# A change to a kernel

A Trainium2 kernel in Tile for eight cores. Each change is traced through the code before it is run; then its result is given, and at the end why.

## The inputs

From the reference program:

~~~python
D_MODEL = 1024
BATCH = 1
SEQ = 256
DEPTH = 2
CONV_DIM = 512
CONV_WIDTH = 31
SB_HEADS = 8
SB_HEAD_DIM = 64
SB_DIM = SB_HEADS * SB_HEAD_DIM
SB_BLOCK = 128
GLA_HEADS = 4
GLA_DK = 128
GLA_DV = 128
GLA_KDIM = GLA_HEADS * GLA_DK
GLA_VDIM = GLA_HEADS * GLA_DV
GLA_GATE_RANK = 16
GLA_GATE_TAU = 16.0
GLA_CHUNK = 64
N_BRANCH = 3
IN_SIZES = (2 * CONV_DIM, 3 * SB_DIM, GLA_KDIM, GLA_KDIM, GLA_VDIM, GLA_VDIM, GLA_GATE_RANK, N_BRANCH * D_MODEL)
IN_COLS = 2 * CONV_DIM + 3 * SB_DIM + 2 * GLA_KDIM + 2 * GLA_VDIM + GLA_GATE_RANK + N_BRANCH * D_MODEL
D_FF = 2816
N_EXPERTS = 8
TOP_K = 2
D_FF_EXPERT = 3584
N_ADA = 6
EPS = 1e-6
kernel_name = 'hybrid_gated_conv_stickbreak_gla_moe'
_drawn_inputs = setup_float32
def setup_float32(seed: int = 0) -> dict:
    key = jax.random.key(0)
    ks = iter(jax.random.split(key, 40))
    def nrm(shape, scale):
        return jax.random.normal(next(ks), shape, jnp.float32) * scale
    def gain(shape):
        return 1.0 + nrm(shape, 0.02)
    L = DEPTH
    ND = (DEPTH + 1) // 2
    NM = DEPTH // 2
    return {
        'x': nrm((BATCH, SEQ, D_MODEL), 1.0),
        'c': nrm((BATCH, D_MODEL), 1.0),
        'ada_w': nrm((L, D_MODEL, N_ADA * D_MODEL), 0.5 * D_MODEL ** -0.5),
        'ada_b': nrm((L, N_ADA * D_MODEL), 0.02),
        'mix_pre_g': gain((L, D_MODEL)),
        'mix_post_g': gain((L, D_MODEL)),
        'ffn_pre_g': gain((L, D_MODEL)),
        'ffn_post_g': gain((L, D_MODEL)),
        'w_in': nrm((L, D_MODEL, IN_COLS), D_MODEL ** -0.5),
        'gla_a2': nrm((L, GLA_GATE_RANK, GLA_KDIM), GLA_GATE_RANK ** -0.5),
        'gla_a_b': nrm((L, GLA_KDIM), 0.02),
        'conv_dw': nrm((L, CONV_WIDTH, CONV_DIM), CONV_WIDTH ** -0.5),
        'conv_dw_b': nrm((L, CONV_DIM), 0.02),
        'conv_ln_g': gain((L, CONV_DIM)),
        'conv_ln_b': nrm((L, CONV_DIM), 0.02),
        'gla_norm_g': gain((L, GLA_VDIM)),
        'w_conv_out': nrm((L, CONV_DIM, D_MODEL), CONV_DIM ** -0.5),
        'w_sb_out': nrm((L, SB_DIM, D_MODEL), SB_DIM ** -0.5),
        'w_gla_out': nrm((L, GLA_VDIM, D_MODEL), GLA_VDIM ** -0.5),
        'w_o': nrm((L, D_MODEL, D_MODEL), D_MODEL ** -0.5),
        'ffn_w_gate': nrm((ND, D_MODEL, D_FF), D_MODEL ** -0.5),
        'ffn_w_up': nrm((ND, D_MODEL, D_FF), D_MODEL ** -0.5),
        'ffn_w_down': nrm((ND, D_FF, D_MODEL), D_FF ** -0.5),
        'router_w': nrm((NM, D_MODEL, N_EXPERTS), D_MODEL ** -0.5),
        'moe_w_gate': nrm((NM, N_EXPERTS, D_MODEL, D_FF_EXPERT), D_MODEL ** -0.5),
        'moe_w_up': nrm((NM, N_EXPERTS, D_MODEL, D_FF_EXPERT), D_MODEL ** -0.5),
        'moe_w_down': nrm((NM, N_EXPERTS, D_FF_EXPERT, D_MODEL), D_FF_EXPERT ** -0.5),
    }
def setup_float32(seed=0):
    import zlib
    import numpy as np
    out = dict(_drawn_inputs(seed))
    spreads = {}
    factors = {'mix_post_g': 2.83,
     'ffn_post_g': 4.062,
     'gla_a_b': 8.0,
     'conv_dw_b': 4.358,
     'conv_ln_g': 3.386,
     'gla_norm_g': 8.0}
    for name, (base, spread) in spreads.items():
        noise = np.random.default_rng([zlib.crc32(name.encode()), seed]).standard_normal(out[name].shape)
        drawn = base * np.exp(spread * noise) if base else spread * noise
        out[name] = __import__('jax').numpy.asarray(drawn.astype(out[name].dtype))
    for name, factor in factors.items():
        out[name] = (out[name] * factor).astype(out[name].dtype)
    return out
def setup_inputs():
    return {k: jnp.asarray(v).astype(jnp.bfloat16) for k, v in setup_float32(0).items()}
~~~

## The kernel

This version passes the check below. Parts that the changes do not touch are left out, as marked.

~~~python
from concourse import mybir
import concourse.bass as bass
F32 = mybir.dt.float32
BF = mybir.dt.bfloat16
H16 = mybir.dt.float16
AF = mybir.ActivationFunctionType
OP = mybir.AluOpType
AXL = mybir.AxisListType
AX = ("core_a", "core_b", "hbm")
HD = ("core_a", "core_b")
G8 = [list(range(8))]
EPS = 1e-6
def input_shard_spec():
    return {
        "ada_w": (None, None, AX),
        "ada_b": (None, AX),
        "gla_a2": (None, None, HD),
        "gla_a_b": (None, HD),
        "conv_dw": (None, None, AX),
        "conv_dw_b": (None, AX),
        "conv_ln_g": (None, AX),
        "conv_ln_b": (None, AX),
# ... lines 23 to 33 left out
    }
def bc_mid(ap, n):
    p, f = ap.shape
    return ap.unsqueeze(1).broadcast_to([p, n, f])
def bc_last(ap, n):
    p, f = ap.shape
    return ap.unsqueeze(2).broadcast_to([p, f, n])
def kernel(tc, ins, outs):
    nc = tc.nc
    V, A, P, PE = nc.vector, nc.scalar, nc.gpsimd, nc.tensor
    out = outs[0]
    pid = nc.partition_id()
# ... lines 46 to 52 left out
    wk = wk_cm.__enter__()
    def ps(name, dt=F32, w=512):
        return psp.tile([128, w], dt, name=name, tag="bank")
    def dyn(w, base, width, stride):
        return w[:, bass.ds(pid * stride + base, width)].rearrange("(k p) f -> p k f", p=128)
    phase = [None, []]
    dep = mybir.DependencyInfo(mybir.DependencyClass.NoSync, mybir.DependencyReason.DATA)
    def ACT(o, i, f, **kw):
        r = A.activation(o, i, f, **kw)
        if f in (AF.Exp, AF.Ln, AF.Tanh) and phase[0] is not None:
            tc.add_manual_dep(r.ins, phase[0].ins.name, dep, reason="table phase")
            phase[1].append(r)
        return r
    def set_phase(nm):
        p = A.preload_act_table_set(nm)
        for r in phase[1]:
            tc.add_manual_dep(p.ins, r.ins.name, dep, reason="table phase")
        phase[0], phase[1] = p, []
    def sigmoid(o, x):
        V.tensor_scalar_max(o, x, -80.0)
        ACT(o, o, AF.Exp, scale=-1.0)
        ACT(o, o, AF.Ln, bias=1.0)
        ACT(o, o, AF.Exp, scale=-1.0)
    def sig_mul(o, e, x):
        V.tensor_scalar_add(e, e, 1.0)
        V.reciprocal(e, e)
        V.tensor_tensor(o, x, e, OP.mult)
    def rsqrt(o, i, eps, scale=1.0):
        ACT(o, i, AF.Ln, bias=eps, scale=scale)
        ACT(o, o, AF.Exp, scale=-0.5)
    set_phase("natural_log_exp_and_others")
    zer = cst.tile([8, 512], H16, name="zer")
    V.memset(zer[:], 0.0)
    epst = cst.tile([128, 3], F32, name="epst")
    for i, v in enumerate((EPS, 1024 * EPS, 128 * EPS)):
        V.memset(epst[:, i:i + 1], v)
    onesf = cst.tile([128, 128], F32, name="onesf")
    V.memset(onesf[:], 1.0)
    negones = wk.tile([128, 128], F32, name="negones", tag="t1k", bufs=14)
    V.memset(negones[:], -1.0)
    idf = cst.tile([128, 128], F32, name="idf")
    P.affine_select(out=idf[:], in_=onesf[:], pattern=[[-1, 128]], compare_op=OP.is_equal, fill=0.0, base=0, channel_multiplier=1)
    idb = cst.tile([128, 128], BF, name="idb")
    V.tensor_copy(idb[:], idf[:])
    idh = cst.tile([128, 128], H16, name="idh")
    V.tensor_copy(idh[:], idf[:])
    msk = cst.tile([128, 128], F32, name="msk")
    P.affine_select(out=msk[:], in_=onesf[:], pattern=[[1, 128]], compare_op=OP.is_gt, fill=0.0, base=0, channel_multiplier=-1)
    mneg = cst.tile([128, 128], BF, name="mneg")
    V.tensor_scalar(mneg[:], msk[:], 30000.0, -30000.0, OP.mult, OP.add)
    nu = cst.tile([128, 128], F32, name="nu")
    P.affine_select(out=nu[:], in_=negones[:], pattern=[[-1, 128]], compare_op=OP.is_ge, fill=0.0, base=0, channel_multiplier=1)
    nuh = cst.tile([128, 128], H16, name="nuh")
    V.tensor_copy(nuh[:], nu[:])
    noh = cst.tile([128, 128], H16, name="noh")
    V.memset(noh[:], -1.0)
    mg = cst.tile([128, 128], F32, name="mg")
    P.affine_select(out=mg[:], in_=onesf[:], pattern=[[1, 128]], compare_op=OP.is_ge, fill=0.0, base=0, channel_multiplier=-1)
    P.memset(mg[0:64, 64:128], 0.0)
    smk = cst.tile([128, 256], F32, name="smk")
    V.memset(smk[:], 1.0)
    V.memset(smk[:].rearrange("p (n c) -> p n c", n=4)[:, :, 0:1], 0.0)
    sel = cst.tile([128, 2], F32, name="sel")
# ... lines 116 to 118 left out
    sel8 = cst.tile([128, 8, 2], F32, name="sel8")
# ... lines 120 to 122 left out
    selt = cst.tile([16, 128], F32, name="selt")
    V.tensor_copy(selt[:], pst[0:16, 0:128])
    ioi = cst.tile([128, 129], mybir.dt.int32, name="ioi")
    P.iota(ioi[:, 0:128], pattern=[[1, 128]], base=1, channel_multiplier=0)
    P.iota(ioi[:, 128:129], pattern=[[0, 1]], base=1, channel_multiplier=1)
    iof = cst.tile([128, 2, 128], H16, name="iof")
    V.tensor_copy(iof[:, 0, :], ioi[:, 0:128])
    V.tensor_scalar_add(iof[:, 1, :], iof[:, 0, :], 128.0)
    iop = cst.tile([128, 4], F32, name="iop")
# ... lines 132 to 134 left out
    onesh = cst.tile([8, 128], H16, name="onesh")
    V.memset(onesh[:], 1.0)
    rowsA = cst.tile([20, 128], BF, name="rowsA")
    nc.sync.dma_start(out=rowsA[0:8, :], in_=ins["c"].rearrange("o (k p) -> (o k) p", p=128))
    nc.scalar.dma_start(out=rowsA[8:20, :], in_=ins["ada_b"].rearrange("l (k p) -> (l k) p", p=128))
    xt = wk.tile([128, 2, 1024], BF, name="xt", tag="pt")
    for j in range(2):
        nc.sync.dma_start(out=xt[:, j, :], in_=ins["x"][0, 128 * j:128 * j + 128, :])
    rows = cst.tile([64, 128], BF, name="rows")
    for i, n in enumerate(["mix_pre_g", "mix_post_g", "ffn_pre_g", "ffn_post_g"]):
        P.dma_start(out=rows[16 * i:16 * i + 16, :], in_=ins[n].rearrange("l (k p) -> (l k) p", p=128))
    rows2 = cst.tile([72, 128], BF, name="rows2")
    P.dma_start(out=rows2[0:62, 0:64], in_=ins["conv_dw"].rearrange("l j c -> (l j) c"))
    for i, n in enumerate(["conv_dw_b", "conv_ln_g", "conv_ln_b", "gla_norm_g"]):
        P.dma_start(out=rows2[62 + 2 * i:64 + 2 * i, 0:64], in_=ins[n][:, :])
    rows3 = cst.tile([2, 128], BF, name="rows3")
    P.dma_start(out=rows3[:], in_=ins["gla_a_b"][:, :])
    a2b = cst.tile([16, 2, 128], BF, name="a2b")
    P.dma_start(out=a2b[:], in_=ins["gla_a2"].rearrange("l r c -> r l c"))
    xo = wk.tile([32, 1024], BF, name="xo", tag="pr")
    nc.scalar.dma_start(out=xo[:], in_=ins["x"][0][bass.ds(pid * 32, 32), :])
    rwb = cst.tile([128, 8, 8], BF, name="rwb")
    P.dma_start(out=rwb[:], in_=ins["router_w"][0].rearrange("(k p) e -> p k e", p=128))
# ... lines 158 to 160 left out
    def LD(out, in_):
        r = nc.sync.dma_start(out=out, in_=in_)
        if gate[0] is not None:
            tc.add_manual_dep(r.ins, gate[0].ins.name, sync_dep, reason="load window")
        if phase[0] is not None:
            if len(flight) >= depth[0]:
                tc.add_manual_dep(r.ins, flight[-depth[0]].ins.name, sync_dep, reason="few loads in flight")
            flight.append(r)
        return r
    def block(kind):
        if kind == "a":
            return wp.tile([128, 7168], BF, name="blka", tag="blka", bufs=5)
        return wp.tile([128, 5120], BF, name="blkb", tag="blkb", bufs=4)
    def part(b, o, *dims):
        n = 1
        for q in dims:
            n *= q
        v = b[:, o:o + n]
        if len(dims) == 2:
            return v.rearrange("p (a f) -> p a f", a=dims[0])
        return v.rearrange("p (a c f) -> p a c f", a=dims[0], c=dims[1])
    def load_ada(l):
        adaw[l] = part(block("a"), 0, 8, 768)
        src = ins["ada_w"][l].rearrange("(k p) f -> p k f", p=128)
        for h in range(2):
            LD(adaw[l][:, 4 * h:4 * h + 4, :], src[:, 4 * h:4 * h + 4, :])
    W = [dict(), dict()]
    def load_mixer(l):
# ... lines 189 to 193 left out
        def mk(nm, shape):
            if nm in ("wlr", "wo"):
                return wp.tile(shape, BF, name=nm, tag=nm, bufs=1)
            n = 1
            for q in shape[1:]:
                n *= q
            w = "b" if nm in ("wgt", "wco", "wsg") else "a"
            d["n" + w] += n
            return part(d[w], d["n" + w] - n, *shape[1:])
# ... lines 203 to 225 left out
    def load_outs(l):
        d = W[l]
        d["co"] = d["mk"]("wco", [128, 8, 128])
        src = ins["w_conv_out"][l].rearrange("(r c) f -> c r f", c=64)
        LD(d["co"][0:64], src)
        LD(d["co"][64:128], src)
        d["sg"] = d["mk"]("wsg", [128, 8, 128])
        LD(d["sg"][0:64], ins["w_sb_out"][l].rearrange("(r c) f -> c r f", c=64))
        LD(d["sg"][64:128], ins["w_gla_out"][l].rearrange("(r c) f -> c r f", c=64))
        d["o"] = d["mk"]("wo", [128, 8, 128])
        LD(d["o"][:], ins["w_o"][l].rearrange("(k p) f -> p k f", p=128))
    def load_ffn():
        d = W[0]
        fa, fb = block("a"), block("b")
        for n in ("gate", "up"):
            d[n] = part(fa, 2816 * (n == "up"), 8, 352)
            LD(d[n][:], ins["ffn_w_" + n][0].rearrange("(k p) f -> p k f", p=128))
        d["down"] = part(fb, 0, 3, 1024)
        wd = ins["ffn_w_down"][0]
        LD(d["down"][:, 0:2, :], wd[0:256].rearrange("(k p) f -> p k f", p=128))
        LD(d["down"][0:96, 2, :], wd[256:352])
    MOE = []
    def load_gu(e, b=None):
        gu = part(block("a") if b is None else b, 0, 8, 896)
        sg = ins["moe_w_gate"][0, e].rearrange("(k p) f -> p k f", p=128)
        su = ins["moe_w_up"][0, e].rearrange("(k p) f -> p k f", p=128)
        for h in range(2):
            ks = slice(4 * h, 4 * h + 4)
            LD(gu[:, ks, 0:448], sg[:, ks, :])
            LD(gu[:, ks, 448:512], su[:, ks, 384:448])
            LD(gu[:, ks, 512:896], su[:, ks, 0:384])
        GU[e] = gu
    def load_dn(e):
        dn = part(block("b"), 0, 4, 1024)
        wd = ins["moe_w_down"][0, e]
        LD(dn[:, 0:2, :], wd[0:256].rearrange("(k p) f -> p k f", p=128))
        LD(dn[:, 2, :], wd[256:384])
        LD(dn[:, 3, :], wd[320:448])
        DN[e] = dn
    GU, DN = [None] * 8, [None] * 8
# ... lines 266 to 268 left out
    vec = cst.tile([128, 84], F32, name="vec")
# ... lines 270 to 273 left out
    ce = cst.tile([128, 8], F32, name="ce")
    ACT(ce[:], cT, AF.Exp, scale=-1.0)
    cond = cst.tile([128, 8], F32, name="cond")
    sig_mul(cond[:], ce[:], cT)
    chl = cst.tile([128, 8, 2], H16, name="chl")
# ... lines 279 to 282 left out
    V.tensor_copy(vec[:, 0:64], prt1[:, 0:64])
    def gather(ev, mine, pattern, kind="repeat"):
        with tc.collective(replica_groups=G8, shared_outs=[ev], sems=1) as cc:
            (r,) = cc.sems
            inc = cc.remote_dma_broadcast_einops(ev, mine, remote_sem=r, **{kind: pattern})
            cc.wait_inc(r, inc, acquire=[ev])
    a2f = cst.tile([16, 2, 128], F32, name="a2f")
    def late_vectors():
        def after(r):
            tc.add_manual_dep(r.ins, ADA0[0].ins.name, dep, reason="behind the first ada")
# ... lines 293 to 297 left out
        vec2 = cst.tile([128, 72], F32, name="vec2")
        V.tensor_copy(vec2[:], prt2[:, 0:72])
        nvec2 = cst.tile([128, 72], F32, name="nvec2")
        V.tensor_scalar_mul(nvec2[:], vec2[:], -1.0)
        gng = cst.tile([128, 2], F32, name="gng")
# ... lines 303 to 305 left out
    MOD = [None, None]
    def ada(l):
# ... lines 308 to 311 left out
        m0 = wk.tile([128, 6], F32, name=f"m0_{l}")
        V.reduce_sum(m0[:], pm[:, 0:12].rearrange("p (j t) -> p j t", t=2), axis=AXL.X)
        ADA0.append(V.tensor_add(m0[:], m0[:], vec[:, 72 + 6 * l:78 + 6 * l]))
        mod = cst.tile([128, 8, 6], F32, name=f"mod{l}")
# ... lines 316 to 321 left out
        for nm, sc, gi in (("am", 8, 0), ("af", 32, 2)):
            t = cst.tile([128, 8], F32, name=f"{nm}{l}")
            V.scalar_tensor_tensor(t[:], m[:, sc:sc + 8], 1.0, g(gi), OP.add, OP.mult)
            d[nm] = t[:]
            t2 = cst.tile([128, 8], F32, name=f"{nm}x{l}")
            V.tensor_scalar_mul(t2[:], t[:], 32.0)
            d[nm + "32"] = t2[:]
        for nm, sc, gi in (("gm", 16, 1), ("gf", 40, 3)):
            t = cst.tile([128, 8], F32, name=f"{nm}{l}")
            V.scalar_tensor_tensor(t[:], m[:, sc:sc + 8], 32.0, g(gi), OP.mult, OP.mult)
            d[nm] = t[:]
        MOD[l] = d
    ss = wk.tile([128, 2], F32, name="ss")
    xn = wk.tile([128, 2, 1024], F32, name="xn", tag="big")
    for j in range(2):
        ACT(xn[:, j, :], xt[:, j, :], AF.Square, accum_out=ss[:, j:j + 1])
    rs0 = wk.tile([128, 2], F32, name="rs0")
# ... lines 339 to 341 left out
    X = cst.tile([128, 8, 32], F32, name="X")
# ... lines 343 to 347 left out
    hT = wk.tile([128, 8, 8, 32], H16, name="hT", tag="hT", bufs=2)
# ... lines 349 to 360 left out
    def sub_norm(y, gp, a32, sh, l, nm, last=False):
        v = wk.tile([128, 4, 8, 32], F32, name="nv", tag="big")
        sr = wk.tile([128, 4, 32], F32, name="sr", tag="sr")
        def total(a, b):
            pn = ps(f"pn{a}_{nm}")
            V.reduce_sum(sr[:, a:b], v[:, a:b].rearrange("p i k t -> p i t k"), axis=AXL.X)
            PE.matmul(pn[:, 0:32 * (b - a)], lhsT=onesf[:], rhs=sr[:, a:b].rearrange("p i t -> p (i t)"), start=True, stop=True)
            return pn
        if not last:
            P.tensor_tensor(v[:, 3], X[:], X[:], OP.mult)
            pX = total(3, 4)
            sX = wk.tile([128, 32], F32, name="sX", tag="sX")
            A.copy(sX[:], pX[:, 0:32])
        ACT(v[:, 0], y, AF.Square)
        yg = wk.tile([128, 8, 32], F32, name="yg", tag="t1", bufs=2)
        V.tensor_tensor(yg[:], y, bc_last(gp, 32), OP.mult)
        pn = total(0, 1)
# ... lines 378 to 381 left out
        rs = wk.tile([128, 32], F32, name="rs", tag="rs", bufs=2)
# ... lines 383 to 387 left out
        s2 = wk.tile([128, 32], F32, name="s2", tag="rs2", bufs=2)
        s3 = wk.tile([128, 32], F32, name="s3", tag="rs3", bufs=2)
# ... lines 390 to 394 left out
        rs2 = wk.tile([128, 32], F32, name="rs2", tag="rs", bufs=2)
# ... lines 396 to 398 left out
        xa = wk.tile([128, 8, 32], F32, name="xa", tag="t1", bufs=2)
        V.tensor_tensor(xa[:], X[:], bc_last(a32, 32), OP.mult)
        V.tensor_tensor(xa[:], xa[:], bc_mid(rs2[:], 8), OP.mult)
        h32 = None if nm != "m1" else cst.tile([128, 8, 32], F32, name="h32", tag="h32")
        ho = cst.tile([128, 256], H16, name="ho", tag="ho", bufs=2)
# ... lines 404 to 407 left out
    def gather_h(hp):
        ho = hp[1]
        hh = wk.tile([128, 8, 8, 32], H16, name="hT", tag="hT", bufs=2)
        gather(hh[:].rearrange("p r k t -> p r (k t)"), ho[:], "R p f -> S p R f")
        return hh
    def mixer(l, hT):
        d = W[l]
        def proj(name, wt, M):
            pt = ps(name)
            pv = pt[0:M, 0:256].rearrange("p (r t) -> p r t", r=8)
            for k in range(8):
                lastmm[0] = PE.matmul(pv, lhsT=wt[:, k, :], rhs=hT[:, :, k, :], start=(k == 0), stop=(k == 7))
            return pt
        def wt(nm, shape, dt=F32, bufs=1):
            n = 1
            for q in shape[1:]:
                n *= q
            sh = {"hc": "pt", "me": "pr"}.get(nm)
            if sh:
                return wk.tile(shape, dt, name=nm, tag=sh)
            if dt == F32 and n <= 256:
                return wk.tile(shape, dt, name=nm, tag="t1k", bufs=14)
            return wk.tile(shape, dt, name=nm, tag=nm, bufs=bufs)
# ... lines 431 to 454 left out
        Y = wt("Y", [128, 158], H16)
# ... lines 456 to 525 left out
        def zz(dst, stop):
            PE.matmul(dst[:, 0:256], lhsT=kT[:, 0:128], rhs=qT[:], start=True, stop=stop)
# ... lines 528 to 552 left out
        S = []
# ... lines 554 to 595 left out
        ev = wk.tile([128, 8, 384], H16, name="ev", tag="ev")
# ... lines 597 to 617 left out
        mc = wt("mc", [128, 256])
# ... lines 619 to 625 left out
        me = wt("me", [128, 8, 256], H16)
        gather(me[:], m16[:], "R p f -> S p R f")
        py = ps(f"py{l}")
        for r in range(8):
            PE.matmul(py[:, 0:256], lhsT=d["o"][:, r, :], rhs=me[:, r, :], start=(r == 0), stop=(r == 7))
        yo = wt("yo", [128, 8, 32])
        A.mul(yo[:], py[:, 0:256].rearrange("p (s t) -> p s t", s=8), 0.5)
        ye = wt("ye", [128, 8, 32])
        gather(ye[:], yo[:], "R p S f -> S p R f", kind="rearrange")
        return ye
    def evac(pt, banks):
        for k in range(8):
            src = banks[k // 2][:, 256 * (k % 2):256 * (k % 2) + 256].rearrange("p (s t) -> p s t", s=8)
            if k % 2:
                V.tensor_scalar_mul(pt[:, :, k, :], src, 0.5)
            else:
                A.mul(pt[:, :, k, :], src, 0.5)
    def exchange(pt, nm):
        pr = wk.tile([128, 8, 256], H16, name="pr", tag="pr", bufs=1)
        gather(pr[:], pt[:].rearrange("p s k t -> p s (k t)"), "R p S f -> S p R f", kind="rearrange")
        acc = ps(f"acc_{nm}")
        for r in range(8):
            PE.matmul(acc[:, 0:256], lhsT=idh[:], rhs=pr[:, r, :], start=(r == 0), stop=(r == 7))
        return acc[:, 0:256].rearrange("p (k t) -> p k t", k=8)
    def ffn(hT):
        d = W[0]
        set_phase("exp_and_others")
        act = wk.tile([128, 3, 256], H16, name="act", tag="hs", bufs=2)
        for i, M in enumerate((128, 128, 96)):
            pg, pu = ps(f"fg{i}"), ps(f"fu{i}")
            for pt, wn in ((pg, "gate"), (pu, "up")):
                pv = pt[0:M, 0:256].rearrange("p (r t) -> p r t", r=8)
                for k in range(8):
                    lastmm[0] = PE.matmul(pv, lhsT=d[wn][:, k, 128 * i:128 * i + M], rhs=hT[:, :, k, :], start=(k == 0), stop=(k == 7))
            if i == 0:
                gate[0] = lastmm[0]
                load_gu(0)
                load_gu(1)
            e = wk.tile([128, 256], F32, name="fe", tag="th", bufs=2)
            ACT(e[0:M], pg[0:M, 0:256], AF.Tanh, scale=0.5)
            V.scalar_tensor_tensor(e[0:M], e[0:M], 1.0, pg[0:M, 0:256], OP.add, OP.mult)
            V.tensor_tensor(act[0:M, i, :], e[0:M], pu[0:M, 0:256], OP.mult)
        banks = [ps(f"fd{b}") for b in range(4)]
# ... lines 669 to 672 left out
        pt = wk.tile([128, 8, 8, 32], H16, name="pt", tag="pt", bufs=1)
# ... lines 674 to 676 left out
    def route(h32, ho):
        hv = ho[:].rearrange("p (k t) -> p k t", k=8)
        hl = wk.tile([128, 8, 32], H16, name="hl", tag="ho", bufs=2)
        V.tensor_tensor(hl[:], h32[:], hv, OP.subtract)
        pl = ps("pl")
        for k in range(8):
            PE.matmul(pl[0:32, 0:8], lhsT=hv[:, k, :], rhs=rwb[:, k, :], start=(k == 0), stop=False)
        for k in range(8):
            PE.matmul(pl[0:32, 0:8], lhsT=hl[:, k, :], rhs=rwb[:, k, :], start=False, stop=(k == 7))
        lg = wk.tile([32, 8], F32, name="lg")
        V.tensor_copy(lg[:], pl[0:32, 0:8])
        mx = wk.tile([32, 8], F32, name="mx")
        V.max(mx[:], lg[:])
        ex = wk.tile([32, 9], F32, name="ex")
        nm1 = wk.tile([32, 1], F32, name="nm1")
        V.tensor_scalar_mul(nm1[:], mx[:, 0:1], -1.0)
        ACT(ex[:, 0:8], lg[:], AF.Exp, bias=nm1[:])
        ACT(ex[:, 8:9], mx[:, 1:2], AF.Exp, bias=nm1[:])
        V.tensor_scalar_add(ex[:, 8:9], ex[:, 8:9], 1.0)
        V.reciprocal(ex[:, 8:9], ex[:, 8:9])
        cmb = wk.tile([32, 8], F32, name="cmb")
        V.tensor_scalar(cmb[:], lg[:], mx[:, 1:2], ex[:, 8:9], OP.is_ge, OP.mult)
        V.tensor_tensor(cmb[:], cmb[:], ex[:, 0:8], OP.mult)
        pct = ps("pct")
        PE.transpose(pct[0:8, 0:32], cmb[:], idf[0:32, 0:32])
        ct = wk.tile([8, 32], F32, name="ct")
        V.tensor_copy(ct[:], pct[0:8, 0:32])
        call = wk.tile([8, 8, 32], F32, name="call")
        gather(call[:], ct[:], "R p f -> S p R f")
        return call
    def token_rows(ho):
        hr = wk.tile([32, 1024], H16, name="hr", tag="th", bufs=2)
        pr_ = ps("hr_ps", H16, 1024)
        for k in range(8):
            PE.transpose(pr_[0:32, 128 * k:128 * k + 128], ho[:, 32 * k:32 * k + 32], idh[:])
        A.copy(hr[:, 0:512], pr_[0:32, 0:512])
        V.tensor_copy(hr[:, 512:1024], pr_[0:32, 512:1024])
        htok = wk.tile([128, 2, 1024], H16, name="htok", tag="hT", bufs=2)
        with tc.collective(replica_groups=G8, shared_outs=[htok[:]], sems=1) as cc:
            (r,) = cc.sems
            inc = 0
            for j in range(2):
                inc += cc.remote_dma_broadcast_einops(htok[:, j, :], hr[16 * j:16 * j + 16, :], remote_sem=r, repeat="R p f -> S (R p) f")
            cc.wait_inc(r, inc, acquire=[htok[:]])
        return htok
    def moe(h32, ho):
        ET = mybir.EngineType
        I32 = mybir.dt.int32
        ys = wk.tile([128, 8, 640], H16, name="ys")
        P.memset(ys[:], 0.0)
        acts = [wk.tile([128, 4, 128], BF, name=f"mact{i}") for i in range(2)]
        for a in acts:
            V.memset(a[0:64, 3, :], 0.0)
        htok = token_rows(ho)
        call = route(h32, ho)
        set_phase("exp_and_others")
        callf = call[:].rearrange("e r t -> e (r t)")
        mk_ = wk.tile([8, 256], F32, name="mk_")
        gate[0] = V.tensor_single_scalar(mk_[:], callf, 0.0, op=OP.is_gt)
        depth[0] = 6
        load_dn(3)
        load_gu(5, wk.tile([128, 7168], BF, name="gu5", tag="gu5"))
        cum = wk.tile([8, 256], F32, name="cum")
        V.tensor_tensor_scan(cum[:], onesf[0:8, 0:1].broadcast_to([8, 256]), mk_[:], 0.0, OP.mult, OP.add)
        posp = wk.tile([8, 2, 8, 16], F32, name="posp")
        cv = cum[:].rearrange("e (r j q) -> e j r q", r=8, j=2)
# ... lines 743 to 746 left out
        for j in range(2):
            PE.transpose(pt_[:, 8 * j:8 * j + 8], posp[:, j].rearrange("e r q -> e (r q)"), idf[0:8, 0:8])
        posT = wk.tile([128, 16], F32, name="posT")
        V.tensor_copy(posT[:], pt_[:, 0:16])
        nn = wk.tile([8, 2], F32, name="nn")
        V.tensor_scalar_min(nn[:, 0:1], cum[:, 255:256], 128.0)
        V.tensor_scalar(nn[:, 1:2], cum[:, 255:256], -128.0, 0.0, OP.add, OP.max)
        pof = ps("pof")
        PE.matmul(pof[0:8, 0:2], lhsT=msk[0:8, 0:8], rhs=nn[:], start=True, stop=True)
        PE.matmul(pof[0:8, 2:3], lhsT=onesf[0:8, 0:8], rhs=nn[:, 0:1], start=True, stop=True)
        ofs = wk.tile([8, 4], F32, name="ofs")
        V.tensor_copy(ofs[:, 0:3], pof[0:8, 0:3])
        V.tensor_tensor(ofs[:, 1:2], ofs[:, 1:2], ofs[:, 2:3], OP.add)
        pin = ps("pin")
        for c, t in enumerate((ofs[:, 0:1], ofs[:, 1:2], nn[:, 0:1])):
            PE.matmul(pin[0:1, 8 * c:8 * c + 8], lhsT=t, rhs=idf[0:8, 0:8], start=True, stop=True)
        PE.matmul(pin[0:1, 24:25], lhsT=nn[:, 1:2], rhs=onesf[0:8, 0:1], start=True, stop=True)
        ints = wk.tile([1, 25], I32, name="ints")
        V.tensor_copy(ints[:], pin[0:1, 0:25])
# ... lines 766 to 768 left out
        gs_ = wk.tile([8, 256], F32, name="gs_")
        P.tensor_scalar(gs_[:], cum[:], 128.0, ofs[:, 3:4], OP.is_gt, OP.mult)
        P.tensor_scalar_add(gs_[:], gs_[:], ofs[:, 0:1])
        P.tensor_tensor(gs_[:], gs_[:], cum[:], OP.add)
        prk = ps("prk")
        PE.matmul(prk[0:8, 0:256], lhsT=mg[0:8, 0:8], rhs=mk_[:], start=True, stop=True)
        rk = wk.tile([8, 256], F32, name="rk")
        A.copy(rk[:], prk[0:8, 0:256])
        r4 = wk.tile([8, 4, 256], H16, name="r4")
        for c in range(2):
            mc = wk.tile([8, 256], F32, name="mc_", tag="mc_", bufs=2)
            P.tensor_single_scalar(mc[:], rk[:], float(c + 1), op=OP.is_equal)
            P.tensor_tensor(mc[:], mc[:], mk_[:], OP.mult)
            P.tensor_tensor(r4[:, c, :], mc[:], gs_[:], OP.mult)
            P.tensor_tensor(r4[:, 2 + c, :], mc[:], callf, OP.mult)
        G = wk.tile([128, 2, 8, 128], BF, name="G")
        Sc = wk.tile([128, 4, 256], H16, name="Sc")
        bc = wk.tile([128, 2, 512], H16, name="bc")
        shp = [None] * 8
        def mm(out, lhsT, rhs, e, dyn_, **kw):
            if not dyn_:
                return PE.matmul(out, lhsT=lhsT, rhs=rhs, **kw)
            reg, mv_ = shp[e]
            r = PE.matmul(out.shape_from_register(reg), lhsT=lhsT, rhs=rhs.shape_from_register(reg), **kw)
            tc.add_manual_dep(r.ins, mv_.ins.name, dep, reason="token count of the expert")
            return r
        def make_G(e, b):
            for j in range(2):
                V.tensor_scalar(G[:, j, e, :], iof[:, b, :], posT[:, 8 * j + e:8 * j + e + 1], None, OP.is_equal)
        def pick(e, phs, dyn_):
            hs = wk.tile([128, 8, 128], BF, name="hs", tag="hs", bufs=2)
            for h in range(2):
                ph = phs[h]
                for k in range(4):
                    for j in range(2):
                        c0 = 512 * h + 128 * k
                        mm(ph[:, 128 * k:128 * k + 128], htok[:, j, c0:c0 + 128], G[:, j, e, :], e, dyn_, start=(j == 0), stop=(j == 1))
                dst = hs[:, 4 * h:4 * h + 4, :].rearrange("p k s -> p (k s)")
                if h and e == 0:
                    V.tensor_copy(dst, ph[:])
                else:
                    A.copy(dst, ph[:])
            return hs
        def gate_up(e, gu, hs, pg, pu, dyn_):
            for c in range(7):
                dst = pg[:, 128 * c:128 * c + 128] if c < 4 else pu[:, 128 * c - 512:128 * c - 384]
                for k in range(8):
                    mm(dst, gu[:, k, 128 * c:128 * c + 128], hs[:, k, :], e, dyn_, start=(k == 0), stop=(k == 7))
            th = wk.tile([128, 512], F32, name="th", tag="th", bufs=2)
            ACT(th[:], pg[:], AF.Tanh, scale=0.5)
            V.scalar_tensor_tensor(th[:], th[:], 1.0, pg[:], OP.add, OP.mult)
            act = acts[e % 2]
            V.tensor_tensor(act[:, 0:3, :].rearrange("p i s -> p (i s)"), th[:, 0:384], pu[:, 0:384], OP.mult)
            V.tensor_tensor(act[64:128, 3, :], th[0:64, 384:512], pg[64:128, 384:512], OP.mult)
            return act
        def down(e, dn, act, pds, off, dyn_):
            for h in range(2):
                pd = pds[h]
                for m in range(4):
                    c0 = 512 * h + 128 * m
                    for i in range(4):
                        mm(pd[:, 128 * m:128 * m + 128], dn[:, i, c0:c0 + 128], act[:, i, :], e, dyn_, start=(i == 0), stop=(i == 3))
                dst = ys[:, 4 * h:4 * h + 4, bass.ds(off, 128)]
                src = pd[:].rearrange("p (m s) -> p m s", m=4)
                if h:
                    V.tensor_copy(dst, src)
                else:
                    A.copy(dst, src)
        pgs = [ps(f"mpg{i}") for i in range(2)]
        pus = [ps(f"mpu{i}") for i in range(2)]
        phs = [ps(f"mph{i}") for i in range(2)]
        pds = [ps(f"mpd{i}") for i in range(2)]
        def zero(*ts):
            for t in ts:
                PE.matmul(t[:], lhsT=zer[:, 0:128], rhs=zer[:], start=True, stop=True)
        make_G(0, 0)
        hs = pick(0, phs, False)
        zero(pgs[0], pus[0])
        _, cnt = nc.values_load_multi_w_load_instructions(ints[:, 16:24], engines=[ET.PE], min_val=1, max_val=128)
# ... lines 848 to 851 left out
        for e in range(8):
            act = gate_up(e, GU[e], hs, pgs[e % 2], pus[e % 2], True)
            if e < 2:
                load_dn(e + 4)
# ... lines 856 to 858 left out
            if e < 7:
                make_G(e + 1, 0)
                hs = pick(e + 1, phs, True)
            if e == 0:
                for c in range(4):
                    PE.matmul(pds[c // 2][:, 256 * (c % 2):256 * (c % 2) + 256], lhsT=onesh[:], rhs=r4[:, c, :], start=True, stop=True)
                for c in range(2):
                    A.copy(bc[:, c, :], pds[c][:])
                zero(*pds)
                _, off = nc.values_load_multi_w_load_instructions(ints[:, 0:8], engines=[ET.Activation, ET.DVE], min_val=0, max_val=512)
            if prev is not None:
                down(e - 1, DN[e - 1], prev, pds, off[e - 1], True)
                if e in (3, 4):
                    load_dn(e + 3)
            if 2 <= e < 6:
                b = e - 2
                s2_ = wk.tile([128, 256], H16, name="s2_")
                V.scalar_tensor_tensor(Sc[:, b, :], bc[:, 0, 0:256], iop[:, b:b + 1], bc[:, 1, 0:256], OP.is_equal, OP.mult)
                V.scalar_tensor_tensor(s2_[:], bc[:, 0, 256:512], iop[:, b:b + 1], bc[:, 1, 256:512], OP.is_equal, OP.mult)
                P.tensor_tensor(Sc[:, b, :], Sc[:, b, :], s2_[:], OP.add)
            prev = act
        down(7, DN[7], prev, pds, off[7], True)
        over = nc.values_load(ints[:, 24:25], min_val=0, max_val=256)
        ph = phase[0]
        phase[0] = gate[0] = None
        with tc.If(over > 0):
            _, off1 = nc.values_load_multi_w_load_instructions(ints[:, 8:16], engines=[ET.Activation, ET.DVE], min_val=0, max_val=512)
            for e in range(8):
# ... lines 887 to 893 left out
        recv = wk.tile([128, 8, 512], H16, name="recv", tag="gu5")
        gather(recv[:], ys[:, :, 0:512], "R p S f -> S p R f", kind="rearrange")
        pyt = ps("pyt")
        yt = wk.tile([128, 4, 128], H16, name="yt")
        for b in range(4):
            for r in range(8):
                PE.matmul(pyt[:, 128 * b:128 * b + 128], lhsT=recv[:, r, 128 * b:128 * b + 128], rhs=idh[:], start=(r == 0), stop=(r == 7))
        A.mul(yt[:].rearrange("p b f -> p (b f)"), pyt[:], 0.5)
        pyo = ps("pyo")
        for b in range(4):
            PE.matmul(pyo[:, 0:256], lhsT=yt[:, b, :], rhs=Sc[:, b, :], start=(b == 0), stop=(b == 3))
        yo = wk.tile([128, 8, 32], F32, name="yo2")
        V.tensor_copy(yo[:], pyo[:, 0:256].rearrange("p (s t) -> p s t", s=8))
        ye = wk.tile([128, 8, 32], F32, name="ye2")
        gather(ye[:], yo[:], "R p S f -> S p R f", kind="rearrange")
        return ye
    def last_norm(y, gp):
        sq = wk.tile([128, 8, 32], F32, name="lsq")
        sr = wk.tile([128, 32], F32, name="lsr")
        yg = wk.tile([128, 8, 32], F32, name="lyg")
        V.tensor_tensor(sq[:], y[:], y[:], OP.mult)
        P.tensor_tensor(yg[:], y[:], bc_last(gp, 32), OP.mult)
        V.reduce_sum(sr[:], sq[:].rearrange("p k t -> p t k"), axis=AXL.X)
        pn = ps("lpn")
        PE.matmul(pn[:, 0:32], lhsT=onesf[:], rhs=sr[:], start=True, stop=True)
        v = wk.tile([128, 32], F32, name="lv")
        vh = wk.tile([128, 32], F32, name="lvh")
        r = wk.tile([128, 32], F32, name="lr_")
        q = wk.tile([128, 32], F32, name="lq")
        V.tensor_scalar_add(v[:], pn[:, 0:32], 1024 * EPS)
        V.tensor_scalar_mul(vh[:], v[:], -0.5)
        I32 = mybir.dt.int32
        V.tensor_scalar(r[:].bitcast(I32), v[:].bitcast(I32), -0.5, 1597463007.0, OP.mult, OP.add)
        for _ in range(3):
            V.tensor_tensor(q[:], r[:], vh[:], OP.mult)
            V.tensor_tensor(q[:], q[:], r[:], OP.mult)
            V.scalar_tensor_tensor(r[:], q[:], 1.5, r[:], OP.add, OP.mult)
        V.tensor_tensor(yg[:], yg[:], bc_mid(r[:], 8), OP.mult)
        V.tensor_add(X[:], X[:], yg[:])
    DG = []
    def build_dg(l):
        dg = cst.tile([128, 31, 128], BF, name="dg", tag="dg")
        for j in range(0, 31, 4):
            n = min(4, 31 - j)
            P.tensor_tensor(dg[:, j:j + n, :], bc_mid(idf[:], n), bc_last(vec2[:, 31 * l + j:31 * l + j + n], 128), OP.mult)
        DG.append(dg)
    build_dg(0)
    y = mixer(0, hT)
    build_dg(1)
    h32 = sub_norm(y[:], MOD[0]["gm"], MOD[0]["af32"], MOD[0]["shf"], 0, "m0")
    hh = gather_h(h32)
    ada(1)
    acc = ffn(hh)
    h32 = sub_norm(acc, MOD[0]["gf"], MOD[1]["am32"], MOD[1]["shm"], 1, "f0")
    hh = gather_h(h32)
    y = mixer(1, hh)
    h32 = sub_norm(y[:], MOD[1]["gm"], MOD[1]["af32"], MOD[1]["shf"], 1, "m1")
    wk_cm.__exit__(None, None, None)
    mo_cm = tc.sbuf_pool(name="mo", bufs=1, reuse_waits="tile")
    wk = mo_cm.__enter__()
    acc = moe(*h32)
    last_norm(acc, MOD[1]["gf"])
    fo = wk.tile([32, 1024], BF, name="fo", tag="th", bufs=2)
    for q in range(2):
        pf = ps(f"pf{q}")
        for k in range(4):
            PE.transpose(pf[0:32, 128 * k:128 * k + 128], X[:, 4 * q + k, :], idf[:])
        V.tensor_copy(fo[:, 512 * q:512 * q + 512], pf[0:32, :])
    fe = wk.tile([128, 2, 1024], BF, name="fe_", tag="hT", bufs=2)
    with tc.collective(replica_groups=G8, shared_outs=[fe[:]], sems=1) as cc:
        (r,) = cc.sems
        inc = 0
        for j in range(2):
            inc += cc.remote_dma_broadcast_einops(fe[:, j, :], fo[16 * j:16 * j + 16, :], remote_sem=r, repeat="R p f -> S (R p) f")
        cc.wait_inc(r, inc, acquire=[fe[:]])
    ov_ = out[0].rearrange("(r j q) f -> j r q f", r=8, j=2)
    nc.sync.dma_start(out=ov_[0], in_=fe[:, 0, :])
    nc.scalar.dma_start(out=ov_[1], in_=fe[:, 1, :])
# ... lines 972 to 974 left out
~~~

## The check

Each version is built for the chip and then run in the instruction-level simulator with its race detector on. The run must end, and the outputs must be finite and agree with the reference within bounds. A version can fail by a data race, a semaphore race, a deadlock, NaN or inf, wrong values, a read of memory that it has not written, or a refusal by the build. The simulator fills memory that was never written with NaN and refuses most reads of bytes that still belong to an earlier tile. Tile gives a tile its slot at its first write; tiles of one tag take their slots in the order in which the code first writes them, while other ready work may be reordered; a deadlock over slots is found when the kernel is built. The race detector takes semaphore waits and drains, with what follows from them, as order. Queue order serves between TensorE's matmuls and transposes, except in the row-tile case below; on another engine it does not order a compute instruction's write after an earlier compute instruction's read, whatever the distance. It also counts as data races, when nothing orders them, two engines on one PSUM bank and 32-partition quadrant, reads included; two matmuls from different row tiles of one tiling mode into one bank and quadrant; and two Pool instructions in which different Q7 cores both read or both write the same 16 partitions, the cores being counted from each operand's start partition. A wait on an engine's compute instruction covers its earlier compute instructions. Most reads of SBUF or PSUM bytes last written under another tensor's name are refused, padding included.

## Change 1, to the kernel above

~~~diff
--- before.py
+++ after.py
@@ -704,14 +704,16 @@
         call = wk.tile([8, 8, 32], F32, name="call")
         gather(call[:], ct[:], "R p f -> S p R f")
         return call
-    def token_rows(ho):
-        hr = wk.tile([32, 1024], H16, name="hr", tag="th", bufs=2)
-        pr_ = ps("hr_ps", H16, 1024)
+    def token_rows(ho, nm, tag):
+        hr = wk.tile([32, 1024], H16, name=nm, tag=tag, bufs=1 + (tag == "th"))
+        pr_ = ps(nm + "_ps", H16, 1024)
         for k in range(8):
             PE.transpose(pr_[0:32, 128 * k:128 * k + 128], ho[:, 32 * k:32 * k + 32], idh[:])
         A.copy(hr[:, 0:512], pr_[0:32, 0:512])
         V.tensor_copy(hr[:, 512:1024], pr_[0:32, 512:1024])
-        htok = wk.tile([128, 2, 1024], H16, name="htok", tag="hT", bufs=2)
+        return hr
+    def share_rows(hr, nm):
+        htok = wk.tile([128, 2, 1024], H16, name=nm, tag="hT", bufs=2)
         with tc.collective(replica_groups=G8, shared_outs=[htok[:]], sems=1) as cc:
             (r,) = cc.sems
             inc = 0
@@ -722,13 +724,26 @@
     def moe(h32, ho):
         ET = mybir.EngineType
         I32 = mybir.dt.int32
-        ys = wk.tile([128, 8, 640], H16, name="ys")
+        ys = wk.tile([128, 8, 640], H16, name="ys", tag="ys")
         P.memset(ys[:], 0.0)
         acts = [wk.tile([128, 4, 128], BF, name=f"mact{i}") for i in range(2)]
         for a in acts:
             V.memset(a[0:64, 3, :], 0.0)
-        htok = token_rows(ho)
+        htok = share_rows(token_rows(ho, "hr", "th"), "htok")
         call = route(h32, ho)
+        xh = wk.tile([128, 256], H16, name="xh")
+        V.tensor_copy(xh[:], X[:].rearrange("p k t -> p (k t)"))
+        xr_ = token_rows(xh, "xr", "xr")
+        gow = wk.tile([128, 1], F32, name="gow")
+        V.tensor_scalar_mul(gow[:], MOD[1]["gf"][:, bass.ds(pid, 1)], 1.0 / 32)
+        nhalf = wk.tile([128, 2], F32, name="nhalf")
+        P.memset(nhalf[:], -0.5)
+        gdi = wk.tile([128, 128], F32, name="gdi", tag="th", bufs=2)
+        V.tensor_scalar(gdi[:], idf[:], gow[:], None, OP.mult)
+        pgp = ps("pgp")
+        PE.matmul(pgp[:, 0:128], lhsT=onesf[:], rhs=gdi[:], start=True, stop=True)
+        gpr = wk.tile([128, 128], F32, name="gpr")
+        A.copy(gpr[:], pgp[:, 0:128])
         set_phase("exp_and_others")
         callf = call[:].rearrange("e r t -> e (r t)")
         mk_ = wk.tile([8, 256], F32, name="mk_")
@@ -779,8 +794,9 @@
             mc = wk.tile([8, 256], F32, name="mc_", tag="mc_", bufs=2)
             P.tensor_single_scalar(mc[:], rk[:], float(c + 1), op=OP.is_equal)
             P.tensor_tensor(mc[:], mc[:], mk_[:], OP.mult)
-            P.tensor_tensor(r4[:, c, :], mc[:], gs_[:], OP.mult)
-            P.tensor_tensor(r4[:, 2 + c, :], mc[:], callf, OP.mult)
+            tq = lambda t: t.rearrange("p (r j q) -> p r j q", r=8, j=2)
+            for o, t in ((c, gs_[:]), (2 + c, callf)):
+                P.tensor_tensor(r4[:, o, :].rearrange("p (j r q) -> p r j q", j=2, r=8), tq(mc[:]), tq(t), OP.mult)
         G = wk.tile([128, 2, 8, 128], BF, name="G")
         Sc = wk.tile([128, 4, 256], H16, name="Sc")
         bc = wk.tile([128, 2, 512], H16, name="bc")
@@ -876,6 +892,8 @@
                 V.scalar_tensor_tensor(Sc[:, b, :], bc[:, 0, 0:256], iop[:, b:b + 1], bc[:, 1, 0:256], OP.is_equal, OP.mult)
                 V.scalar_tensor_tensor(s2_[:], bc[:, 0, 256:512], iop[:, b:b + 1], bc[:, 1, 256:512], OP.is_equal, OP.mult)
                 P.tensor_tensor(Sc[:, b, :], Sc[:, b, :], s2_[:], OP.add)
+            if e == 1:
+                xrow = share_rows(xr_, "xrow")
             prev = act
         down(7, DN[7], prev, pds, off[7], True)
         over = nc.values_load(ints[:, 24:25], min_val=0, max_val=256)
@@ -891,45 +909,41 @@
                 act = gate_up(e, GU[e], hs, ps("og"), ps("ou"), False)
                 down(e, DN[e], act, [ps("od0"), ps("od1")], off1[e], False)
         phase[0] = ph
-        recv = wk.tile([128, 8, 512], H16, name="recv", tag="gu5")
-        gather(recv[:], ys[:, :, 0:512], "R p S f -> S p R f", kind="rearrange")
+        recv = wk.tile([128, 2, 8, 256], H16, name="recv", tag="gu5")
         pyt = ps("pyt")
         yt = wk.tile([128, 4, 128], H16, name="yt")
+        pyo = [ps("pyo0"), ps("pyo1")]
+        for _ in range(14):
+            PE.matmul(pyo[0][:], lhsT=zer[:, 0:128], rhs=zer[:], start=True, stop=True)
+        with tc.collective(replica_groups=G8, shared_outs=[recv[:]], sems=2) as cc:
+            inc = [cc.remote_dma_broadcast_einops(recv[:, i], ys[:, :, 256 * i:256 * i + 256], remote_sem=cc.sems[i], rearrange="R p S f -> S p R f") for i in range(2)]
+            for i in range(2):
+                cc.wait_inc(cc.sems[i], inc[i], acquire=[recv[:, i]])
+        for i in range(2):
+            for b in range(2 * i, 2 * i + 2):
+                for r in range(8):
+                    PE.matmul(pyt[:, 128 * b:128 * b + 128], lhsT=recv[:, i, r, 128 * (b % 2):128 * (b % 2) + 128], rhs=idh[:], start=(r == 0), stop=(r == 7))
+            A.mul(yt[:, 2 * i:2 * i + 2, :].rearrange("p b f -> p (b f)"), pyt[:, 256 * i:256 * i + 256], 0.5)
         for b in range(4):
-            for r in range(8):
-                PE.matmul(pyt[:, 128 * b:128 * b + 128], lhsT=recv[:, r, 128 * b:128 * b + 128], rhs=idh[:], start=(r == 0), stop=(r == 7))
-        A.mul(yt[:].rearrange("p b f -> p (b f)"), pyt[:], 0.5)
-        pyo = ps("pyo")
-        for b in range(4):
-            PE.matmul(pyo[:, 0:256], lhsT=yt[:, b, :], rhs=Sc[:, b, :], start=(b == 0), stop=(b == 3))
-        yo = wk.tile([128, 8, 32], F32, name="yo2")
-        V.tensor_copy(yo[:], pyo[:, 0:256].rearrange("p (s t) -> p s t", s=8))
-        ye = wk.tile([128, 8, 32], F32, name="ye2")
-        gather(ye[:], yo[:], "R p S f -> S p R f", kind="rearrange")
-        return ye
-    def last_norm(y, gp):
-        sq = wk.tile([128, 8, 32], F32, name="lsq")
-        sr = wk.tile([128, 32], F32, name="lsr")
-        yg = wk.tile([128, 8, 32], F32, name="lyg")
-        V.tensor_tensor(sq[:], y[:], y[:], OP.mult)
-        P.tensor_tensor(yg[:], y[:], bc_last(gp, 32), OP.mult)
-        V.reduce_sum(sr[:], sq[:].rearrange("p k t -> p t k"), axis=AXL.X)
-        pn = ps("lpn")
-        PE.matmul(pn[:, 0:32], lhsT=onesf[:], rhs=sr[:], start=True, stop=True)
-        v = wk.tile([128, 32], F32, name="lv")
-        vh = wk.tile([128, 32], F32, name="lvh")
-        r = wk.tile([128, 32], F32, name="lr_")
-        q = wk.tile([128, 32], F32, name="lq")
-        V.tensor_scalar_add(v[:], pn[:, 0:32], 1024 * EPS)
-        V.tensor_scalar_mul(vh[:], v[:], -0.5)
-        I32 = mybir.dt.int32
-        V.tensor_scalar(r[:].bitcast(I32), v[:].bitcast(I32), -0.5, 1597463007.0, OP.mult, OP.add)
-        for _ in range(3):
-            V.tensor_tensor(q[:], r[:], vh[:], OP.mult)
-            V.tensor_tensor(q[:], q[:], r[:], OP.mult)
-            V.scalar_tensor_tensor(r[:], q[:], 1.5, r[:], OP.add, OP.mult)
-        V.tensor_tensor(yg[:], yg[:], bc_mid(r[:], 8), OP.mult)
-        V.tensor_add(X[:], X[:], yg[:])
+            for j in range(2):
+                PE.matmul(pyo[j][:, 0:128], lhsT=Sc[:, b, 128 * j:128 * j + 128], rhs=yt[:, b, :], start=(b == 0), stop=(b == 3))
+        mine = wk.tile([128, 260], H16, name="mine")
+        junk = wk.tile([128, 2, 128], F32, name="junk", tag="th", bufs=2)
+        for j in range(2):
+            A.activation(junk[:, j], pyo[j][:, 0:128], AF.Square, scale=1.0 / 32, accum_out=mine[:, 256 + 2 * j:258 + 2 * j].bitcast(F32))
+            V.tensor_tensor(mine[:, 128 * j:128 * j + 128], pyo[j][:, 0:128], gpr[:], OP.mult)
+        fe = wk.tile([128, 8, 260], H16, name="fe_", tag="ys")
+        gather(fe[:], mine[:], "R p f -> S p R f")
+        s2 = wk.tile([128, 2], F32, name="ls2")
+        V.reduce_sum(s2[:], fe[:, :, 256:260].bitcast(F32).rearrange("p r c -> p c r"), axis=AXL.X)
+        P.tensor_scalar_add(s2[:], s2[:], EPS)
+        P.tensor_tensor(s2[:], s2[:], nhalf[:], OP.pow)
+        fo = wk.tile([128, 2, 8, 128], BF, name="fo")
+        ov_ = out[0].rearrange("(r j q) f -> j r q f", r=8, j=2)
+        xv = xrow[:].rearrange("p j (r f) -> p j r f", r=8)
+        for j in range(2):
+            V.scalar_tensor_tensor(fo[:, j], fe[:, :, 128 * j:128 * j + 128], s2[:, j:j + 1], xv[:, j], OP.mult, OP.add)
+            (nc.scalar if j else nc.sync).dma_start(out=ov_[j], in_=fo[:, j].rearrange("p r f -> p (r f)"))
     DG = []
     def build_dg(l):
         dg = cst.tile([128, 31, 128], BF, name="dg", tag="dg")
@@ -951,23 +965,6 @@
     wk_cm.__exit__(None, None, None)
     mo_cm = tc.sbuf_pool(name="mo", bufs=1, reuse_waits="tile")
     wk = mo_cm.__enter__()
-    acc = moe(*h32)
-    last_norm(acc, MOD[1]["gf"])
-    fo = wk.tile([32, 1024], BF, name="fo", tag="th", bufs=2)
-    for q in range(2):
-        pf = ps(f"pf{q}")
-        for k in range(4):
-            PE.transpose(pf[0:32, 128 * k:128 * k + 128], X[:, 4 * q + k, :], idf[:])
-        V.tensor_copy(fo[:, 512 * q:512 * q + 512], pf[0:32, :])
-    fe = wk.tile([128, 2, 1024], BF, name="fe_", tag="hT", bufs=2)
-    with tc.collective(replica_groups=G8, shared_outs=[fe[:]], sems=1) as cc:
-        (r,) = cc.sems
-        inc = 0
-        for j in range(2):
-            inc += cc.remote_dma_broadcast_einops(fe[:, j, :], fo[16 * j:16 * j + 16, :], remote_sem=r, repeat="R p f -> S (R p) f")
-        cc.wait_inc(r, inc, acquire=[fe[:]])
-    ov_ = out[0].rearrange("(r j q) f -> j r q f", r=8, j=2)
-    nc.sync.dma_start(out=ov_[0], in_=fe[:, 0, :])
-    nc.scalar.dma_start(out=ov_[1], in_=fe[:, 1, :])
+    moe(*h32)
     for cm in (mo_cm, wp_cm, ps_cm, cst_cm):
         cm.__exit__(None, None, None)
~~~

### Trace

1. The diff, hunk by hunk.
- `token_rows` is split. It now builds only `hr` (tag `th` or `xr`, one PSUM bank); `share_rows` does the broadcast into a `[128,2,1024]` tile of tag `hT`, bufs=2.
- In `moe`, `ys` gets tag `ys`. New tiles are `xh`, `xr`, `gow`, `nhalf`, `gdi` (tag `th`) and `gpr`, plus bank `pgp`.
- `r4` is written in column order `(j r q)` instead of `(r j q)`.
- At `e == 1`, `xrow = share_rows(xr_, "xrow")`.
- The tail has `recv` as `[128,2,8,256]` with two semaphores, two `pyo` banks, 14 filler matmuls, `mine`, `junk`, `fe` (tag `ys`), `s2` and `fo`, and the output DMAs. `last_norm` goes.
- The main-level transposes and the last broadcast go.

2. Tag `th`. First writes run `hr`, `gdi`, then `th` for e=0, 1, ..., 7, and last `junk`. Neither is needed after a third `th` tile is first written, so two slots suffice. `junk` is 1024 B in a 2048 B slot. `xr`, which lives until e=1, has its own tag; had it been in `th` it would have held a slot until then.

3. Tag `hT`. In pool `mo` only `htok` and `xrow` use it, with two slots. `htok` is read by every `pick`, also inside the `If`; `xrow` is read at the end. No third tile exists.

4. Can the collective at e=1 hang? It stands in unconditional Python code, so every core issues it in the same place among the collectives. Its source `xr` depends on `xh` and eight transposes. Nothing before it waits on `xrow`, so no cycle forms.

5. PSUM. `xr_ps` and `pgp` are short-lived banks before the eight standing ones (`pgs`, `pus`, `phs`, `pds`). At the tail the first writes run `pyo0` (filler), `pyt`, `pyo1`, after the standing banks have had their last readers. The fillers write `pyo[0][:]`, and the group at b=0 then starts with `start=True` on columns 0:128; both are PE instructions, whose matmuls complete in program order. For i=0, b=0,1 fill `pyt[:, 0:256]` and `A.mul` reads it; for i=1 the PE writes columns 256:512 of that same bank. Is that a collision? Tile orders two engines on one bank of one tensor, so b=2 waits for the `A.mul`. Its `start` clears bits and leaves data, as the Trainium skill's PSUM page states, and the groups of b=0,1 are finished. The `pyo` groups interleave over b, but j=0 and j=1 lie in separate banks.

6. `pyo[j]` is read by ScalarE (Square) and VectorE (multiply). Read against read on one bank counts as a collision. It is one tensor, and Tile serializes any same-bank pair of two engines; `A.copy`/`V.tensor_copy` on `pr_` have the same form. That suspicion falls.

7. `recv`. Broadcast i sends `ys[:, :, 256i:256i+256]` to `recv[:, i]`, shape p,R,f = [128,8,256]. Block b reads `recv[:, i, r, 128*(b%2):...]`: b=0 takes slots 0..127, b=3 takes i=1, offset 128, slots 384..511. Each half has its own semaphore and its own `wait_inc`, so increments of one cannot satisfy the wait of the other.

8. `fe` takes the slot of `ys` (4160 B in 10240 B). Could another core write `fe` while this core still sends `ys`? `fe` is a shared output; its readiness follows the slot's release, which depends on all accessors of `ys`, both sends included. The sends need only the receivers' `recv`, allotted earlier, so no circular wait arises. Every byte of `fe` is written by the gather: columns 0:256 from the VectorE products, 256:260 from the two accumulators.

9. `accum_out=mine[:, 256+2j:258+2j].bitcast(F32)` covers bytes 512..515 and 516..519, aligned to 4. `fe[:, :, 256:260].bitcast(F32)` has row step 260 halves = 130 floats, giving [128,8,2]; after the rearrange the reduction over r yields [128,2]. Accumulation stays fp32.

10. Token order. New column c = 128j+16r+q holds token 32r+16j+q. Source views `p r j q` of `mc`, `gs_`, `callf` match the destination view `p r j q`; each has three free dims. `bc` and `Sc` carry the columns on unchanged. `pyo[j]` has partition 16r+q; `xrow[:, j]` receives `hr[16j:16j+16]` at partition 16R+p; `ov_[j]` enumerates r,q. All three agree.

11. Features. Core S receives block k=S of `ys`, and the gather puts sender R at `fe[:, R]`, so r is the feature block, as in `xv`. `gow` is column `pid` of `gf`, divided by 32. The matmul with all-ones lhsT gives gpr[m,n] = gow[n]: the gain of feature n on each partition.

12. Norm. Old: 32·g·y/sqrt(Σy²+1024·EPS) = g·y/sqrt(mean+EPS). New: Square with scale 1/32 sums y²/1024, eight cores add to the mean, EPS is added, and power −0.5 follows. The values are equal. `X` in fp16 rounds less than the bf16 output does, and `xh` reads `X` after the last `sub_norm`, where the removed `V.add` also took it.

13. Operands. Pool touches only SBUF (`s2`, `nhalf`), starting at partition 0, so the same cores serve the same partitions. `OP.pow` in a Pool `tensor_tensor` and `bass.ds(pid, 1)` on a VectorE operand are new forms; the Trainium skill does not say either is barred. `pid` comes from `nc.partition_id()`; whether it is loaded on VectorE is left open. `scalar_tensor_tensor` reads two SBUF inputs from the same quadrant with a [P,1] fp32 scalar; legal.

14. Space, from printed tiles, bytes per partition. Constants about 23264; `wp` 5·14336+4·10240+2048+1280 = 115968; `mo` before about 69312; together about 208540. Added: 512+2048+512+520+4096 and about 128 small = 7816. Removed: `yo2`, `ye2`, `lsq`, `lyg` 4096 and five of 128 = 4736. The new sum is about 211600 against about 212,800 (about 208 KiB). It fits by about 1.2 KB, less small-tile padding and any tile in left-out lines.

15. Weighing. No order, slot, index or value fault stands. The remaining risks are the narrow space margin and the builder's view of Pool `pow` and the VectorE `pid` slice. The riskiest new access is the remote write into `fe` over `ys`, closed by `gather(fe[:], ...)` declaring `fe` in `shared_outs`, so readiness follows the release of `ys`. The forecast is a pass.

Verdict before the run: it passes the check (chance of passing: 75 in 100).

### Result

The version produced NaN or inf.

~~~text
concourse.bass_interp.WorkerFailure: Worker process crashed during simulation: 4 (exit code 1), 5 (exit code 1), 7 (exit code 1), 8 (exit code 1)
Worker 4 raised bass_rust.NonfiniteError: mine_4156 has 8 nan elements, 0.02403846153846154%
(The other workers' errors are in this exception's `raised`, and on stderr.)
~~~

## Trying a fix

Worker 4's message counts 8 nan elements in `mine`. 8 / 0.00024038 is 33280, or 128 * 260, so the whole tile is judged as fp16. Columns 256:260 hold no fp16 values: `accum_out=mine[:, 256 + 2 * j:258 + 2 * j].bitcast(F32)` puts two fp32 sums there, and `gather(fe[:], mine[:], ...)` reads their halves as H16. The low half of a sum is mantissa bits; about one in 32 has its five exponent bits set, about 8 of 256. Both sums can be finite. The H16 declaration of `mine` sets this off, and `fe` repeats it. The repair needs a carrier type in which every word is finite. F32 supplies it: a pair of fp16 products has an all-ones fp32 exponent only if its upper product is already inf or NaN. One gather and exact sums remain.

~~~diff
--- before.py
+++ after.py
@@ -928,13 +928,13 @@
             for j in range(2):
                 PE.matmul(pyo[j][:, 0:128], lhsT=Sc[:, b, 128 * j:128 * j + 128], rhs=yt[:, b, :], start=(b == 0), stop=(b == 3))
-        mine = wk.tile([128, 260], H16, name="mine")
+        mine = wk.tile([128, 130], F32, name="mine")
         junk = wk.tile([128, 2, 128], F32, name="junk", tag="th", bufs=2)
         for j in range(2):
-            A.activation(junk[:, j], pyo[j][:, 0:128], AF.Square, scale=1.0 / 32, accum_out=mine[:, 256 + 2 * j:258 + 2 * j].bitcast(F32))
-            V.tensor_tensor(mine[:, 128 * j:128 * j + 128], pyo[j][:, 0:128], gpr[:], OP.mult)
-        fe = wk.tile([128, 8, 260], H16, name="fe_", tag="ys")
+            A.activation(junk[:, j], pyo[j][:, 0:128], AF.Square, scale=1.0 / 32, accum_out=mine[:, 128 + j:129 + j])
+            V.tensor_tensor(mine[:, 64 * j:64 * j + 64].bitcast(H16), pyo[j][:, 0:128], gpr[:], OP.mult)
+        fe = wk.tile([128, 8, 130], F32, name="fe_", tag="ys")
         gather(fe[:], mine[:], "R p f -> S p R f")
         s2 = wk.tile([128, 2], F32, name="ls2")
-        V.reduce_sum(s2[:], fe[:, :, 256:260].bitcast(F32).rearrange("p r c -> p c r"), axis=AXL.X)
+        V.reduce_sum(s2[:], fe[:, :, 128:130].rearrange("p r c -> p c r"), axis=AXL.X)
         P.tensor_scalar_add(s2[:], s2[:], EPS)
         P.tensor_tensor(s2[:], s2[:], nhalf[:], OP.pow)
@@ -943,5 +943,5 @@
         xv = xrow[:].rearrange("p j (r f) -> p j r f", r=8)
         for j in range(2):
-            V.scalar_tensor_tensor(fo[:, j], fe[:, :, 128 * j:128 * j + 128], s2[:, j:j + 1], xv[:, j], OP.mult, OP.add)
+            V.scalar_tensor_tensor(fo[:, j], fe[:, :, 64 * j:64 * j + 64].bitcast(H16), s2[:, j:j + 1], xv[:, j], OP.mult, OP.add)
             (nc.scalar if j else nc.sync).dma_start(out=ov_[j], in_=fo[:, j].rearrange("p r f -> p (r f)"))
     DG = []
~~~

The gather now moves 130 fp32 words per row, the same 520 bytes at the same offsets, and each word is finite while the products are. `fe` stays at 4160 bytes, so slots and space do not change. The new form is a bitcast from F32 down to H16 on slices, the reverse of the one that built. What follows the gather, such as the Pool `OP.pow` and the output tolerance, has not yet been shown to work and could hide a second fault; a pass is likely. Chance of passing: 83 in 100.

The patched version passed the check.

The pass confirms that `F32` as the declared type of `mine` and `fe` satisfies the check, and that Pool `OP.pow` and the downward bitcast are accepted. The patch only quiets the check: the same 520 bytes per partition are sent and read back as before. It gives up no overlap and no part of the change. The cause's claim that the `gather` is the reader remains likely, since no message names the instruction. The patched version was not run on a chip.

## Why change 1 failed

The rule is that where the checker judges an operand that an instruction or a DMA reads, it does so in the dtype of the view through which it is read; for `mine[:]`, which takes no bitcast, that is the declared `H16`. That the whole tile was judged as fp16 comes from the message, and the rule likely applied when the `gather` read the tile. Before the change `yo2` and `ye2` were `F32` and held fp32 values, and the sums of squares stayed in `F32` tiles on their own core. The sums were read back as fp32 in the failing version too. On a chip the broadcast would move the same bytes, so only the checker objects.

The trace in hindsight. Step 9 quoted the fatal line and stopped at layout: alignment to 4, the row step of 130 floats, the `[128,2]` reduction, "Accumulation stays fp32". The reader in between was passed over: `gather(fe[:], mine[:], "R p f -> S p R f")` takes the whole tile under its declared `H16`. With "NaN or inf" among the check's faults, the suspicion was available before the run; that a tile on the way to the output is judged too shows only in the message.

Step 8 asked when `fe` may be written and who writes each of its bytes, not how the last four columns of `mine` read as fp16. Step 15's "No order, slot, index or value fault stands" is therefore false under the check, which found NaN values in `mine`, and so is its forecast of a pass. It ranked space, `pow` and the `pid` slice as the risks; the patched version keeps all three and passes.

Step 2 also omits tiles: `gate_up` inside `tc.If(over > 0)` writes further `th` tiles before `junk`. That does not alter its conclusion.

To carry over. Where a change packs fp32 results into an fp16 tile by bitcast and sends the whole tile, read every word in the dtype of the view that the send takes, which without a bitcast is the declared dtype: arbitrary mantissa halves can be fp16 NaN or inf, while finite fp16 pairs in an fp32 tile do not make fp32 NaN.
